# A change to a kernel

A Trainium2 kernel in Tile. Each change is traced through the code before it is run; then its result is given, and at the end why.

## The reference

~~~python
import math
import jax, jax.numpy as jnp
from jax import lax
import numpy as np
D_MODEL = 1024
BATCH = 1
SEQ = 1024
DEPTH = 2
N_A_LAYERS = DEPTH // 2
N_B_LAYERS = DEPTH - N_A_LAYERS
GLA_HEADS = 4
GLA_DK = D_MODEL // 2
GLA_DV = D_MODEL
GLA_HK = GLA_DK // GLA_HEADS
GLA_HV = GLA_DV // GLA_HEADS
GLA_GATE_RANK = 16
GLA_GATE_NORM = 16.0
GLA_CHUNK = 64
DIFF_HEADS = 8
DIFF_HD = D_MODEL // (2 * DIFF_HEADS)
DIFF_VD = 2 * DIFF_HD
DIFF_QK = DIFF_HEADS * 2 * DIFF_HD
DIFF_V = DIFF_HEADS * DIFF_VD
Q_BLOCK = 128
ROPE_THETA = 10000.0
D_FF = 2816
CONV_WIDTH = 3
EPS = 1e-6
kernel_name = 'yoco_gla_diffattn_convffn'
def rmsnorm(x, w):
    xf = x.astype(jnp.float32)
    y = xf * lax.rsqrt(jnp.mean(xf * xf, axis=-1, keepdims=True) + EPS)
    return (y * w.astype(jnp.float32)).astype(x.dtype)
def rope_tables(seq):
    pos = jnp.arange(seq, dtype=jnp.float32)
    inv = ROPE_THETA ** (-jnp.arange(0, DIFF_HD, 2, dtype=jnp.float32) / DIFF_HD)
    f = pos[:, None] * inv[None, :]
    emb = jnp.concatenate([f, f], axis=-1)
    return jnp.cos(emb), jnp.sin(emb)
def apply_rope(x, cos, sin):
    c = cos[None, :, None, None, :]
    s = sin[None, :, None, None, :]
    x1, x2 = jnp.split(x, 2, axis=-1)
    rot = jnp.concatenate([-x2, x1], axis=-1)
    return (x.astype(jnp.float32) * c + rot.astype(jnp.float32) * s).astype(x.dtype)
def gla_mix(h, w_qkvg, w_gk1, w_gk2, b_gk, onorm_w, w_o):
    B, S, _ = h.shape
    C = GLA_CHUNK
    N = S // C
    proj = h @ w_qkvg
    q, k, v, g = jnp.split(proj, [GLA_DK, 2 * GLA_DK, 2 * GLA_DK + GLA_DV], axis=-1)
    gk = jax.nn.log_sigmoid(((h @ w_gk1) @ w_gk2 + b_gk).astype(jnp.float32)) / GLA_GATE_NORM
    def heads_k(t):
        return t.astype(jnp.float32).reshape(B, N, C, GLA_HEADS, GLA_HK).transpose(0, 3, 1, 2, 4)
    q = heads_k(q) * (GLA_HK ** -0.5)
    k = heads_k(k)
    gk = heads_k(gk)
    v = v.astype(jnp.float32).reshape(B, N, C, GLA_HEADS, GLA_HV).transpose(0, 3, 1, 2, 4)
    b = jnp.cumsum(gk, axis=3)
    b_last = b[:, :, :, -1:, :]
    q_in = q * jnp.exp(b)
    k_in = k * jnp.exp(-b)
    k_end = k * jnp.exp(b_last - b)
    causal = jnp.tril(jnp.ones((C, C), dtype=bool))
    scores = jnp.einsum('bhncd,bhnjd->bhncj', q_in, k_in)
    scores = jnp.where(causal, scores, 0.0)
    o_intra = jnp.einsum('bhncj,bhnje->bhnce', scores, v)
    contrib = jnp.einsum('bhncd,bhnce->bhnde', k_end, v)
    decay = jnp.exp(b_last[:, :, :, 0, :])
    def step(state, inp):
        d, c = inp
        return d[..., None] * state + c, state
    init = jnp.zeros((B, GLA_HEADS, GLA_HK, GLA_HV), jnp.float32)
    _, s_prev = lax.scan(step, init, (jnp.moveaxis(decay, 2, 0), jnp.moveaxis(contrib, 2, 0)))
    s_prev = jnp.moveaxis(s_prev, 0, 2)
    o_inter = jnp.einsum('bhncd,bhnde->bhnce', q_in, s_prev)
    o = (o_intra + o_inter).transpose(0, 2, 3, 1, 4).reshape(B, S, GLA_HEADS, GLA_HV)
    o = rmsnorm(o.astype(h.dtype), onorm_w).reshape(B, S, GLA_DV)
    o = o * jax.nn.silu(g)
    return o @ w_o
def shared_kv(h, kv_norm_w, w_kv, cos, sin):
    B, S, _ = h.shape
    kv = rmsnorm(h, kv_norm_w) @ w_kv
    k, v = jnp.split(kv, [DIFF_QK], axis=-1)
    k = apply_rope(k.reshape(B, S, DIFF_HEADS, 2, DIFF_HD), cos, sin)
    v = v.reshape(B, S, DIFF_HEADS, DIFF_VD)
    return k, v
def diff_attn(h, k_sh, v_sh, w_q, lam_p, subln_w, w_o, lam_init, cos, sin):
    B, S, _ = h.shape
    q = apply_rope((h @ w_q).reshape(B, S, DIFF_HEADS, 2, DIFF_HD), cos, sin)
    lp = lam_p.astype(jnp.float32)
    lam = jnp.exp(jnp.sum(lp[0] * lp[1])) - jnp.exp(jnp.sum(lp[2] * lp[3])) + lam_init
    nqb = S // Q_BLOCK
    qb = jnp.moveaxis(q.reshape(B, nqb, Q_BLOCK, DIFF_HEADS, 2, DIFF_HD), 1, 0)
    kpos = jnp.arange(S)
    scale = DIFF_HD ** -0.5
    def block(args):
        qblk, i = args
        s = jnp.einsum('bqhcd,bkhcd->bhcqk', qblk, k_sh).astype(jnp.float32) * scale
        qpos = i * Q_BLOCK + jnp.arange(Q_BLOCK)
        mask = kpos[None, :] <= qpos[:, None]
        s = jnp.where(mask[None, None, None], s, -jnp.inf)
        p = jax.nn.softmax(s, axis=-1)
        a = p[:, :, 0] - lam * p[:, :, 1]
        return jnp.einsum('bhqk,bkhe->bqhe', a.astype(v_sh.dtype), v_sh)
    o = lax.map(block, (qb, jnp.arange(nqb)))
    o = jnp.moveaxis(o, 0, 1).reshape(B, S, DIFF_HEADS, DIFF_VD)
    o = rmsnorm(o, subln_w) * (1.0 - lam_init)
    return o.reshape(B, S, DIFF_V) @ w_o
def conv_ffn(h, w_in, conv_w, conv_b, w_out):
    S = h.shape[1]
    u = h @ w_in
    up = jnp.pad(u, ((0, 0), (CONV_WIDTH - 1, 0), (0, 0)))
    c = sum(up[:, j:j + S, :] * conv_w[j] for j in range(CONV_WIDTH)) + conv_b
    a, g = jnp.split(c, 2, axis=-1)
    return (jax.nn.silu(g) * a) @ w_out
def setup_inputs(seed: int = 0) -> dict:
    key = jax.random.key(seed)
    ks = jax.random.split(key, 24)
    def nrm(k, shape, scale):
        return jax.random.normal(k, shape, jnp.float32) * scale
    def gain(k, shape):
        return 1.0 + 0.02 * jax.random.normal(k, shape, jnp.float32)
    D = D_MODEL
    return {
        'x': nrm(ks[0], (BATCH, SEQ, D), 1.0),
        'attn_norm_w': gain(ks[1], (DEPTH, D)),
        'ffn_norm_w': gain(ks[2], (DEPTH, D)),
        'gla_w_qkvg': nrm(ks[3], (N_A_LAYERS, D, 2 * GLA_DK + 2 * GLA_DV), D ** -0.5),
        'gla_w_gk1': nrm(ks[4], (N_A_LAYERS, D, GLA_GATE_RANK), D ** -0.5),
        'gla_w_gk2': nrm(ks[5], (N_A_LAYERS, GLA_GATE_RANK, GLA_DK), GLA_GATE_RANK ** -0.5),
        'gla_b_gk': nrm(ks[6], (N_A_LAYERS, GLA_DK), 0.1),
        'gla_onorm_w': gain(ks[7], (N_A_LAYERS, GLA_HV)),
        'gla_w_o': nrm(ks[8], (N_A_LAYERS, GLA_DV, D), GLA_DV ** -0.5),
        'kv_norm_w': gain(ks[9], (D,)),
        'w_kv': nrm(ks[10], (D, DIFF_QK + DIFF_V), D ** -0.5),
        'diff_w_q': nrm(ks[11], (N_B_LAYERS, D, DIFF_QK), D ** -0.5),
        'diff_lambda': nrm(ks[12], (N_B_LAYERS, 4, DIFF_HD), 0.1),
        'diff_subln_w': gain(ks[13], (N_B_LAYERS, DIFF_VD)),
        'diff_w_o': nrm(ks[14], (N_B_LAYERS, DIFF_V, D), DIFF_V ** -0.5),
        'ffn_w_in': nrm(ks[15], (DEPTH, D, 2 * D_FF), D ** -0.5),
        'ffn_conv_w': nrm(ks[16], (DEPTH, CONV_WIDTH, 2 * D_FF), CONV_WIDTH ** -0.5),
        'ffn_conv_b': nrm(ks[17], (DEPTH, 2 * D_FF), 0.02),
        'ffn_w_out': nrm(ks[18], (DEPTH, D_FF, D), D_FF ** -0.5),
        'final_norm_w': gain(ks[19], (D,)),
    }
def reference(x, attn_norm_w, ffn_norm_w, gla_w_qkvg, gla_w_gk1, gla_w_gk2, gla_b_gk, gla_onorm_w, gla_w_o,
              kv_norm_w, w_kv, diff_w_q, diff_lambda, diff_subln_w, diff_w_o,
              ffn_w_in, ffn_conv_w, ffn_conv_b, ffn_w_out, final_norm_w):
    S = x.shape[1]
    cos, sin = rope_tables(S)
    h = x
    k_sh = None
    v_sh = None
    for l in range(DEPTH):
        if l == N_A_LAYERS:
            k_sh, v_sh = shared_kv(h, kv_norm_w, w_kv, cos, sin)
        a_in = rmsnorm(h, attn_norm_w[l])
        if l < N_A_LAYERS:
            h = h + gla_mix(a_in, gla_w_qkvg[l], gla_w_gk1[l], gla_w_gk2[l], gla_b_gk[l], gla_onorm_w[l], gla_w_o[l])
        else:
            j = l - N_A_LAYERS
            lam_init = 0.8 - 0.6 * math.exp(-0.3 * l)
            h = h + diff_attn(a_in, k_sh, v_sh, diff_w_q[j], diff_lambda[j], diff_subln_w[j], diff_w_o[j], lam_init, cos, sin)
        h = h + conv_ffn(rmsnorm(h, ffn_norm_w[l]), ffn_w_in[l], ffn_conv_w[l], ffn_conv_b[l], ffn_w_out[l])
    return rmsnorm(h, final_norm_w)
_drawn_inputs = setup_inputs
def setup_inputs(seed=0):
    import zlib
    import numpy as np
    out = dict(_drawn_inputs(seed))
    spreads = {}
    factors = {'ffn_norm_w': 2.716,
     'gla_onorm_w': 3.798,
     'kv_norm_w': 3.954,
     'diff_subln_w': 5.78,
     'final_norm_w': 2.83}
    for name, (base, spread) in spreads.items():
        noise = np.random.default_rng([zlib.crc32(name.encode()), seed]).standard_normal(out[name].shape)
        drawn = base * np.exp(spread * noise) if base else spread * noise
        out[name] = __import__('jax').numpy.asarray(drawn.astype(out[name].dtype))
    for name, factor in factors.items():
        out[name] = (out[name] * factor).astype(out[name].dtype)
    return out
~~~

## The kernel

This version passes the check below. Parts that the changes do not touch are left out, as marked.

~~~python
import math
from collections import deque
from contextlib import ExitStack
import concourse.bass as bass
import concourse.tile as tile
from concourse import mybir
from concourse._compat import with_exitstack
F32 = mybir.dt.float32
F32R = mybir.dt.float32r
BF16 = mybir.dt.bfloat16
AF = mybir.ActivationFunctionType
ALU = mybir.AluOpType
AX = mybir.AxisListType
P = 128
S = 1024
D = 1024
ND = D // P
NB = S // P
HALF = 512
EPS = 1e-6
GH, GK, GV, GR = 4, 128, 256, 16
AH, HD, VD = 8, 64, 128
DFF = 2816
NF = DFF // P
NSLOT = 44
T256 = 7
WIN = 6
LASTF = 4
VGP = 4
OGP = 4
LAM_INIT = 0.8 - 0.6 * math.exp(-0.3 * 1)
NEG = -3.0e38
# ... lines 33 to 59 left out
):
    nc = tc.nc
    PE, ACT, DVE, POOL = nc.tensor, nc.scalar, nc.vector, nc.gpsimd
    const = ctx.enter_context(tc.tile_pool(name="const", bufs=1))
    up = ctx.enter_context(tc.tile_pool(name="up", bufs=NSLOT))
    sm = ctx.enter_context(tc.tile_pool(name="sm", bufs=3))
    pp = ctx.enter_context(tc.tile_pool(name="pp", bufs=8, space=bass.MemoryType.PSUM))
    dram = ctx.enter_context(tc.tile_pool(name="dram", bufs=1, space=bass.MemoryType.DRAM))
    count = [0]
    def uid(s):
        count[0] += 1
        return f"{s}_{count[0]}"
    def U(name, dt=F32):
        return up.tile([P, 1026], dt, tag="u", name=uid(name))[:, 0:1024]
    def rawtile(name):
        return up.tile([P, 1024], F32, tag="raw", name=uid(name), bufs=4)
    def PS(name):
        return pp.tile([P, 512], F32, tag="p", name=uid(name))
    def H(hf):
        return slice(hf * HALF, (hf + 1) * HALF)
    def tt(eng, o, a, b, op):
        eng.tensor_tensor(out=o, in0=a, in1=b, op=op)
    def stt(eng, o, a, s, b, op0, op1):
        eng.scalar_tensor_tensor(out=o, in0=a, scalar=s, in1=b, op0=op0, op1=op1)
    def lo_of(eng, lo, x, hi, scale=1.0):
        stt(eng, lo, x, scale, hi.bitcast(F32), ALU.mult, ALU.subtract)
    ctx.enter_context(tc.manual_schedule(engines={PE.engine, ACT.engine, nc.sync.engine}))
    ACT.preload_act_table_set("natural_log_exp_and_others")
    gains_sb = const.tile([P, 6, ND], F32, name="gains_sb")
    nc.sync.dma_start(gains_sb, gains.rearrange("p (g d) -> p g d", g=6))
    ones = const.tile([P, P], F32, name="ones")
    POOL.memset(ones, 1.0)
    nhalf = const.tile([P, NB], F32, name="nhalf")
    POOL.memset(nhalf, -0.5)
    def gain(g, d):
        return gains_sb[:, g, d:d + 1]
# ... lines 96 to 103 left out
    def plan_ffn(l):
        for i in range(NF):
            plan.append((w_in[l, i], w_in[l, NF + i], "pair"))
        for hf in range(2):
            for f in range(NF):
                plan.append((w_out[l, f], None))
    plan_ffn(0)
    def plan_v(c):
        for j in range(4):
            plan.append((w_v[c * 4 + j], (G_KV, 2 * j, 2)))
# ... lines 114 to 120 left out
    plan_ffn(1)
    loaded, ready = deque(), deque()
    nxt, pair, first = [0], [], [True]
    LOADS, AHEAD, WENG = 3, 2, DVE
    def emit_load():
        src, *g = plan[nxt[0]]
        nxt[0] += 1
        raw = rawtile("raw")
        nc.sync.dma_start(raw, src)
        if g[-1] == "pair":
            raw = raw, rawtile("raw")
            nc.sync.dma_start(raw[1], g[0])
        loaded.append((raw, g[-1]))
    def emit_split(eng=None):
# ... lines 135 to 138 left out
        if not loaded:
            emit_load()
        raw, g = loaded.popleft()
        if g == "pair":
            pair.append(pieces(*raw, first[0]))
# ... lines 144 to 159 left out
    def halves(x, name, eng=None):
        t = U(name, F32R)
        ACT.activation(t[:, H(0)], x, AF.Copy)
        if eng is POOL:
            tt(POOL, t[:, H(1)], x, t[:, H(0)].bitcast(F32), ALU.subtract)
        else:
            lo_of(DVE, t[:, H(1)], x, t[:, H(0)])
        return t
# ... lines 168 to 186 left out
    def emit_piece():
        ready.append(next(pair[0]))
    def prefetch(n, eng=None):
        while len(ready) < n and (pair or loaded or nxt[0] < len(plan)):
            emit_split(eng)
        while nxt[0] < len(plan) and (not loaded if plan[nxt[0]][-1] == "pair" else
                                      len(loaded) + len(ready) < max(n, LOADS)):
            emit_load()
    def take():
        prefetch(1)
        r = ready.popleft()
        prefetch(AHEAD)
        return r
    def proj_half(w, X, hf, ps=None, ks=range(ND)):
        wh, wl = (t.rearrange("p (k n) -> p k n", k=ND) for t in w)
        o = PS("pf") if ps is None else ps
        for k in ks:
            xh, xl = X[k]
            PE.matmul(o, wh[:, k], xh[:, H(hf)], start=(k == 0), stop=False)
            PE.matmul(o, wl[:, k], xh[:, H(hf)], start=False, stop=False)
            PE.matmul(o, wh[:, k], xl[:, H(hf)], start=False, stop=(k == ND - 1))
        return o
    def proj_F(w, X):
        return [proj_half(w, X, hf) for hf in range(2)]
    def rsqrt_small(y, ssq_ps, n, width, eps=None):
        m = sm.tile([P, NB], F32, tag="rs_m", name=uid("rs_m"))[:, 0:width]
        t = sm.tile([P, NB], F32, tag="rs_t", name=uid("rs_t"))[:, 0:width]
        y0 = sm.tile([P, NB], F32, tag="rs_y", name=uid("rs_y"))[:, 0:width]
# ... lines 215 to 221 left out
        DVE.tensor_scalar(out=t, in0=t, scalar1=-0.5, scalar2=1.5, op0=ALU.mult, op1=ALU.add)
        tt(DVE, y, y0, t, ALU.mult)
    def bcast_rows(col8, hf):
        ps = PS("rb")
        for b in range(4):
            c = col8[:, 4 * hf + b:4 * hf + b + 1]
            PE.matmul(ps[:, b * P:(b + 1) * P], c.broadcast_to([P, P]), ident, start=True, stop=True)
        return ps
    def split(x, scale=1.0, eng=DVE):
        xh = U("xh", F32R)
        xl = U("xl", F32R)
        ACT.activation(xh, x, AF.Copy, scale=scale)
        if eng is POOL:
            tt(POOL, xl, x, xh.bitcast(F32), ALU.subtract)
        else:
            lo_of(DVE, xl, x, xh, scale)
        return xh, xl
    class Norm:
        pool_adds = ND - 1
        def __init__(self, g=None, want_split=True):
            self.X, self.n, self.g, self.want = [], 0, g, want_split
        def add(self, x):
            d = self.n
            self.n += 1
            if self.want:
                self.X.append(split(x, scale=1.0 if self.g is None else gain(self.g, d)))
            if d == 0:
                self.acc = U("ssq")
                ACT.activation(self.acc, x, AF.Square)
            else:
                sq = U("sq")
                ACT.activation(sq, x, AF.Square)
                tt(POOL if d < self.pool_adds else DVE, self.acc, self.acc, sq, ALU.add)
        def finish1(self):
            st = PS("st")
            for b in range(NB):
                PE.matmul(st[:, b:b + 1], self.acc[:, b * P:(b + 1) * P], ones[:, 0:1], start=True, stop=True)
            self.rtok = sm.tile([P, NB], F32, tag="rtok", name=uid("rtok"), bufs=2)
            rsqrt_small(self.rtok, st[:, 0:NB], D, NB)
        def finish2(self):
            self.rbc = U("rbc")
            for hf in range(2):
                DVE.tensor_copy(self.rbc[:, H(hf)], bcast_rows(self.rtok, hf))
    class Wide(Norm):
        pool_adds = ND // 2
        def __init__(self, g, hs):
            super().__init__(g, False)
            self.hs, self.xs, self.f = hs, [], {q: [] for q in ("11", "21", "22", "t1", "t2", "t3", "t4")}
# ... lines 270 to 293 left out
    class Late:
        def __init__(self, g=None):
            self.g, self.X = g, []
            self.acc = U("ssq")
            self.rtok = sm.tile([P, NB], F32, tag="rtok", name=uid("rtok"), bufs=2)
            self.rbc = U("rbc")
# ... lines 300 to 315 left out
        def finish1(self, hf):
            st = PS("st")
            for b in range(4):
                c = hf * HALF + b * P
                PE.matmul(st[:, b:b + 1], self.acc[:, c:c + P], ones[:, 0:1], start=True, stop=True)
            rsqrt_small(self.rtok[:, 4 * hf:4 * hf + 4], st[:, 0:4], D, 4)
        def finish2(self, hf):
            DVE.tensor_copy(self.rbc[:, H(hf)], bcast_rows(self.rtok, hf))
            if self.g is None:
                return
            for d in range(ND):
                o = self.X[d][:, H(hf)]
                tt(POOL if d % 3 == 2 else DVE, o, o, self.rbc[:, H(hf)], ALU.mult)
                nc.sync.dma_start(out[d][:, H(hf)], o)
    hs = [[dram.tile([P, S], F32, name=f"hs{l}_{d}") for d in range(ND)] for l in range(2)]
    md = [[dram.tile([P, 2, S], F32, name=f"md{l}_{j}") for j in range(NF // 2)] for l in range(2)]
# ... lines 332 to 338 left out
    X = nm.X
    tps = proj_F(take(), X)
    ident = const.tile([P, P], F32, name="ident")
# ... lines 342 to 347 left out
    bgk_sb = const.tile([P, GH], F32, name="bgk_sb")
# ... lines 349 to 353 left out
    def blocks(t):
        return t.rearrange("p (b t) -> p b t", t=P)
    class Decay:
        def __init__(self, hd):
            self.hd = hd
        def gate(self):
            bias = bgk_sb[:, self.hd:self.hd + 1]
            ab = U("ab")
            self.mn = U("mn")
            for hf in range(2):
                gp = PS("gp")
                PE.matmul(gp, g2h[:, self.hd * P:(self.hd + 1) * P], T[:, H(hf)], start=True, stop=True)
                ACT.activation(ab[:, H(hf)], gp, AF.Abs, bias=bias)
                DVE.tensor_scalar(out=self.mn[:, H(hf)], in0=gp, scalar1=bias, scalar2=0.0, op0=ALU.add, op1=ALU.min)
            ACT.activation(ab, ab, AF.Exp, scale=-1.0)
            ACT.activation(ab, ab, AF.Ln, bias=1.0)
            tt(POOL, self.mn, self.mn, ab, ALU.subtract)
        def scan(self):
            b = self.b = U("b")
            for n in range(NB):
                tk = slice(n * P, (n + 1) * P)
                DVE.tensor_tensor_scan(out=b[:, tk], data0=ones, data1=self.mn[:, tk], initial=0.0,
                                       op0=ALU.mult, op1=ALU.add)
            self.dm = U("dm")
            tt(POOL, blocks(self.dm), blocks(b), blocks(b)[:, :, 63:64].broadcast_to([P, NB, P]), ALU.subtract)
        def exps(self):
            self.ep = U("ep")
            ACT.activation(self.ep, self.dm, AF.Exp, scale=inv)
            ACT.activation(self.dm, self.dm, AF.Exp, scale=-inv)
            ACT.activation(self.b, self.b, AF.Exp, scale=inv)
            self.dec = sm.tile([P, NB], F32, tag="dec", name=uid("dec"), bufs=2)
            DVE.tensor_copy(self.dec, blocks(self.b)[:, :, P - 1])
    class Head:
        def __init__(self, hd):
            self.hd = hd
            self.V = [U("v"), U("v")]
            self.W = [U("wg"), U("wg")]
            self.og, self.a, self.ssq = {}, {}, {}
            self.st = None
        def q(self, hf):
            if hf == 0:
                self.w = take()
                self.qps = []
            self.qps.append(proj_half(self.w, X, hf))
        def q_out(self):
            self.qr = U("qr")
            for hf in range(2):
                tt(DVE, self.qr[:, H(hf)], self.qps[hf], nm.rbc[:, H(hf)], ALU.mult)
        def k(self, hf):
            if hf == 0:
                self.w = take()
                self.kps = []
            else:
                prefetch(VGP)
            self.kps.append(proj_half(self.w, X, hf))
        def k_out(self):
            self.km = U("kr")
            for hf in range(2):
                tt(DVE, self.km[:, H(hf)], self.kps[hf], nm.rbc[:, H(hf)], ALU.mult)
            del self.kps, self.qps, self.w
        def decayed(self, dk):
            self.dec = dk.dec
            tt(DVE, self.km, self.km, dk.dm, ALU.mult)
            self.qm = U("qm")
            stt(DVE, self.qm, self.qr, qscale, dk.ep, ALU.mult, ALU.mult)
            self.ke = U("ke")
            tt(POOL, blocks(self.ke), blocks(self.km), blocks(dk.ep)[:, :, P - 1:P].broadcast_to([P, NB, P]), ALU.mult)
            stt(DVE, self.qr, self.qr, qscale, dk.b, ALU.mult, ALU.mult)
            self.qi = self.qr
        def vg(self, n):
# ... lines 424 to 441 left out
            sg = sm.tile([P, GV], F32, tag="t256", name=uid("sg"), bufs=T256)
# ... lines 443 to 447 left out
        def scores(self, n):
# ... lines 449 to 453 left out
            sc = sm.tile([P, P], F32, tag="t128", name=uid("sc"), bufs=5)
            ACT.activation(sc, wk[:, 0:P], AF.Copy)
            POOL.affine_select(out=sc, in_=sc, pattern=[[1, P]], compare_op=ALU.is_ge, fill=0.0, base=0,
                               channel_multiplier=-1)
            ket = None
            if n < NB - 1:
                ket = sm.tile([P, P], F32, tag="t128", name=uid("ket"), bufs=5)
                DVE.tensor_copy(ket, wk[:, P:2 * P])
            self.a[n] = sc, ket, wk
        def outputs(self, n):
# ... lines 464 to 475 left out
            if n < NB - 1:
                s = sm.tile([P, GV], F32, tag="t256", name=uid("state"), bufs=T256)
# ... lines 478 to 482 left out
            if i == 0:
                self.ssq[j] = sm.tile([P, NB], F32, tag="ossq", name=uid("ossq"), bufs=2)
            junk = sm.tile([P, GV], F32, tag="t256", name=uid("junk"), bufs=T256)
# ... lines 486 to 488 left out
        def norm(self, j):
            ro = sm.tile([P, NB], F32, tag="ro", name=uid("ro"), bufs=2)
            rsqrt_small(ro[:, 0:4], self.ssq[j][:, 0:4], GV, 4)
            for i in range(4):
                w = self.W[j][:, i * GV:(i + 1) * GV]
                ACT.activation(w, w, AF.Copy, scale=ro[:, i:i + 1])
        def turn(self, j):
            og = self.og[j] = U("og")
            for e in range(2):
                tp = PS("tp")
                for i in range(4):
                    PE.transpose(tp[:, i * P:(i + 1) * P], self.W[j][:, i * GV + e * P:i * GV + (e + 1) * P], ident)
                DVE.tensor_copy(og[:, H(e)], tp)
    od = [dram.tile([P, 2, S], F32, name=f"od{i}") for i in range(GH - 1)]
    def spill(hd, head, j):
        if hd < GH - 1:
            nc.sync.dma_start(od[hd][:, :, H(j)], head.og.pop(j).rearrange("p (e t) -> p e t", e=2))
    decs = [Decay(hd) for hd in range(GH)]
    hds = [None] * GH
    def begin(hd):
        hds[hd] = Head(hd)
    side = {}
    def after(hd, u, f, *a):
        side.setdefault(12 * hd + u, []).append((f, a))
    def gate_rank():
        tf = U("tf")
        for hf in range(2):
            tt(DVE, tf[:, H(hf)], tps[hf], nm.rbc[:, H(hf)], ALU.mult)
        ACT.activation(T, tf, AF.Copy)
        lo_of(DVE, T[32:64], tf[32:64], T[32:64])
    T = U("T", F32R)
# ... lines 520 to 527 left out
        def call(name, *a, hd=hd):
            getattr(hds[hd], name)(*a)
# ... lines 530 to 544 left out
    O = []
    def og_load(k):
        t = rawtile("ogr")
        nc.sync.dma_start(t, od[k // 2][:, k % 2])
        O.append(split(t))
    for k in range(OGP):
        after(GH - 1, 12 - OGP + k, og_load, k)
    def run_side(u):
        for f, a in side.pop(u, ()):
            f(*a)
# ... lines 555 to 595 left out
    cv = const.tile([P, 2, 2 * NF, 4], F32, name="cv")
    nc.sync.dma_start(cv, conv.rearrange("p (l f c) -> p l f c", l=2, c=4))
    def ffn(l, nm, g):
        nonlocal AHEAD
        F = nm.f
# ... lines 601 to 610 left out
            elif n == 2:
                tt(DVE, g2 if i == 0 else a1, o, a1, ALU.add)
            elif n == 3:
                tt(DVE, g1, o, a2, ALU.add)
            elif n == 4:
                tt(DVE, g2, o, g1, ALU.add)
                tt(DVE, a2, o, a2, ALU.add)
            elif n == 5:
                tt(DVE, g1, o, g1, ALU.add)
                tt(POOL, ug[:, 2:2 + S], ug[:, 2:2 + S], nm.rbc, ALU.mult)
            else:
                tt(DVE, a2, o, a2, ALU.add)
                tt(POOL, ua[:, 2:2 + S], ua[:, 2:2 + S], nm.rbc, ALU.mult)
        def product(i, n):
            if n == 0:
                ut = [up.tile([P, 1026], F32, tag="u", name=uid("u")) for _ in range(2)]
                for t in ut:
                    POOL.memset(t[:, 0:2], 0.0)
                up_tiles[i] = ut
            w = take()
            o = PS("pf")
            fs = F[("11", "t2", "21", "t3", "t1", "t4", "22")[n]]
            for k in range(ND // 2):
                wh, wl = w[:, k * P:(k + 1) * P], w[:, HALF + k * P:HALF + (k + 1) * P]
                xh, xl = fs[k][:, H(0)], fs[k][:, H(1)]
                PE.matmul(o, wh, xh, start=(k == 0), stop=False)
                PE.matmul(o, wl, xh, start=False, stop=False)
                PE.matmul(o, wh, xl, start=False, stop=(k == ND // 2 - 1))
            return o
        def conv_tile(f, ut):
            c = U("c")
            ACT.activation(c, ut[:, 2:2 + S], AF.Identity, scale=cv[:, l, f, 2:3], bias=cv[:, l, f, 3:4])
            stt(DVE, c, ut[:, 1:1 + S], cv[:, l, f, 1:2], c, ALU.mult, ALU.add)
            stt(DVE, c, ut[:, 0:S], cv[:, l, f, 0:1], c, ALU.mult, ALU.add)
            return c
        ca = {}
        def conv_a(i):
            ca[i] = conv_tile(i, up_tiles[i][0])
            up_tiles[i][0] = None
        def conv_g(i):
            gt = conv_tile(NF + i, up_tiles.pop(i)[1])
            ACT.activation(gt, gt, AF.Silu)
            a = ca.pop(i)
            tt(DVE, a, a, gt, ALU.mult)
            nc.sync.dma_start(md[l][i // 2][:, i % 2], a)
        acc, mp, ws, mraw = {}, {}, {}, deque()
        def load_m(q):
            r = rawtile("mr")
            hf, j = divmod(q, NF // 2)
            nc.sync.dma_start(r.rearrange("p (a t) -> p a t", a=2), md[l][j][:, :, H(hf)])
            mraw.append(r)
        def split_m(q):
            r = mraw.popleft()
            hf, j = divmod(q, NF // 2)
            for e in range(2):
                mp[hf, 2 * j + e] = halves(r[:, H(e)], "mp")
        def unit(hf, f, d):
            if d not in acc:
                acc[d] = PS("out")
            wh, wl = ws[f]
            wd = slice(d * P, (d + 1) * P)
            mh, ml = mp[hf, f][:, H(0)], mp[hf, f][:, H(1)]
            PE.matmul(acc[d], wh[:, wd], mh, start=(f == 0), stop=False)
            PE.matmul(acc[d], wl[:, wd], mh, start=False, stop=False)
            PE.matmul(acc[d], wh[:, wd], ml, start=False, stop=(f == NF - 1))
        AHEAD = WIN
        for i in range(NF):
            for n in range(7) if i else (0, 2, 1, 3, 4, 5, 6):
                if i == NF - 1:
                    AHEAD = max(2, WIN - 1 - n)
                    if n == 4:
                        load_m(0)
                    if n == 6:
                        load_m(1)
                        split_m(0)
                mid(i, n, product(i, n))
                if i == 0 and n == 1:
                    nm.finish1()
                if i == 0 and n == 4:
                    nm.finish2()
                if i > 0 and n == 2:
                    conv_a(i - 1)
                if i > 0 and n == 3:
                    conv_g(i - 1)
        F.clear()
        sink, ht = Late(g), []
        for hf in range(2):
            for f in range(NF):
                ws[f] = take()
                q = hf * NF + f
                if q % 2 == 0:
                    if q // 2 + 2 < NF:
                        load_m(q // 2 + 2)
                    if q // 2 + 1 < NF:
                        split_m(q // 2 + 1)
                if q == 1:
                    conv_a(NF - 1)
                    conv_g(NF - 1)
                if 4 <= q < 4 + ND:
                    t = U("h")
                    nc.sync.dma_start(t, hs[l][f - 4])
                    ht.append(t)
                if hf == 1 and f == 0:
                    for d in range(4):
                        unit(1, 0, d)
                    sink.finish1(0)
                    for d in range(4, 7):
                        unit(1, 0, d)
                elif hf == 1 and f == 1:
                    for d in range(7):
                        unit(1, 1, d)
                    sink.finish2(0)
                    for e in range(2):
                        unit(1, e, 7)
                        del ws[e], mp[1, e]
                elif f < NF - LASTF:
                    for d in range(ND):
                        unit(hf, f, d)
                    del ws[f], mp[hf, f]
            for d in range(ND):
                if hf == 1 and d in (2, 4):
                    prefetch(2 + d // 2)
                for f in range(NF - LASTF, NF):
                    unit(hf, f, d)
                x = ht[d][:, H(hf)]
                tt(DVE, x, acc.pop(d), x, ALU.add)
                sink.add(d, hf, ht[d])
            for f in range(NF - LASTF, NF):
                del ws[f], mp[hf, f]
        return sink
    nkv = ffn(0, nf, None)
    first[0] = True
    AHEAD = 2
    lp = U("lp")[:, 0:4 * HD].rearrange("p (a d) -> p a d", a=4)
    nc.sync.dma_start(lp, lam_p.rearrange("p (a d) -> p a d", a=4))
    sub_sb = const.tile([P, 1], F32, name="sub_sb")
    nc.sync.dma_start(sub_sb, subln)
    maskb = const.tile([P, P], BF16, name="maskb")
    identb = const.tile([P, P], BF16, name="identb")
    DVE.tensor_copy(identb, ident)
    mraw = U("mraw")[:, 0:P]
    nc.sync.dma_start(mraw, maskb_t)
    DVE.tensor_copy(maskb, mraw)
    X = nkv.X
    ls = sm.tile([P, 2], F32, tag="ls", name="ls", bufs=1)
    lj = U("lj")[:, 0:2 * HD].rearrange("p (a d) -> p a d", a=2)
    for j in range(2):
        tt(DVE, lj[:, j], lp[:, 2 * j], lp[:, 2 * j + 1], ALU.mult)
    DVE.tensor_reduce(out=ls, in_=lj, axis=AX.X, op=ALU.add)
    le = sm.tile([P, 2], F32, tag="le", name="le", bufs=1)
    ACT.activation(le, ls, AF.Exp)
    nlam = const.tile([P, 1], F32, name="nlam")
    tt(DVE, nlam, le[:, 1:2], le[:, 0:1], ALU.subtract)
    DVE.tensor_scalar(out=nlam, in0=nlam, scalar1=-LAM_INIT, scalar2=None, op0=ALU.add)
    sub_w = const.tile([P, 1], F32, name="sub_w")
    DVE.tensor_scalar(out=sub_w, in0=sub_sb, scalar1=1.0 - LAM_INIT, scalar2=None, op0=ALU.mult)
    vd = [dram.tile([NB, P, 512], F32, name=f"vd{c}") for c in range(2)]
    kd = [dram.tile([P, S], F32, name=f"kd{i}") for i in range(AH)]
    qd = [dram.tile([P, S], F32, name=f"qd{i}") for i in range(AH)]
    def v_block(c, n, ws):
        vp = PS("vp")
        tk = slice(n * P, (n + 1) * P)
        for k in range(ND):
            xh, xl = X[k]
            wh = ws[k // 2][0][:, H(k % 2)]
            wl = ws[k // 2][1][:, H(k % 2)]
            PE.matmul(vp, xh[:, tk], wh, start=(k == 0), stop=False)
            PE.matmul(vp, xh[:, tk], wl, start=False, stop=False)
            PE.matmul(vp, xl[:, tk], wh, start=False, stop=(k == ND - 1))
        return vp
    def v_out(c, n, vp):
        vt = U("vt")[:, 0:512]
        ACT.activation(vt, vp, AF.Copy, scale=nkv.rtok[:, n:n + 1])
        nc.sync.dma_start(vd[c][n], vt)
    vws = {}
    def v_unit(c, n):
        if n == 0:
            vws[c] = [take() for _ in range(4)]
        vp = v_block(c, n, vws[c])
        if n == NB - 1:
            del vws[c]
        return vp
    pend = []
    for c in range(2):
        for n in range(NB):
            pend.append((c, n, v_unit(c, n)))
            if n >= 4:
                prefetch(n - 3 if c == 0 else 2)
            if c == 0 and n == 0:
                nkv.finish1(1)
            if c == 0 and n == 2:
                nkv.finish2(1)
            v_out(*pend.pop(0))
    del pend
    cosr = U("cosr")
    sinr = U("sinr")
    nc.sync.dma_start(cosr, cos_t)
    nc.sync.dma_start(sinr, sin_t)
    tt(POOL, cosr, cosr, nkv.rbc, ALU.mult)
    tt(POOL, sinr, sinr, nkv.rbc, ALU.mult)
    rp = {}
    def rope_unit(dst, sc, hf, part):
        if hf == 0 and part == 0:
            rp["w"] = take()
            rp["xsb"] = U("xsb")
            rp["y"] = U("y")
        xsb, y = rp["xsb"], rp["y"]
        ps = rp["ps"] = proj_half(rp["w"], X, hf, rp["ps"] if part else None, range(4 * part, 4 * part + 4))
        if part == 0:
            return
        ACT.activation(xsb[:, H(hf)], ps, AF.Copy, scale=sc)
        stt(DVE, y[:, H(hf)], ps, sc, cosr[:, H(hf)], ALU.mult, ALU.mult)
        if hf == 0:
            return
        rp.clear()
        xw = U("xw")
        for q in range(2):
            nc.sync.dma_start(xw[q * HD:(q + 1) * HD], xsb[HD - q * HD:P - q * HD])
        tt(POOL, xw, xw, sinr, ALU.mult)
        tt(DVE, y, y, xw, ALU.add)
        nc.sync.dma_start(dst, y)
    def kq_units(hh):
        return [(rope_unit, dst, sc, hf, part) for dst, sc in ((kd[hh], 1.0), (qd[hh], HD ** -0.5))
                for hf in range(2) for part in range(2)]
    class Attn:
        def __init__(self, hh):
            self.KS, self.q, self.qb = [], [], {}
            self.p, self.ah, self.al, self.sp, self.sq = {}, {}, {}, {}, {}
            self.hh, self.raw, self.vraw = hh, deque(), deque()
        def load(self, j):
            if j < 2:
                r = U("q2")
                self.q.append(r)
            else:
                r = rawtile("st")
                (self.raw if j < 4 else self.vraw).append(r)
            if j < 4:
                src = (qd, kd)[j // 2][self.hh].rearrange("(a c r) s -> c a r s", a=2, c=2)[j % 2]
                nc.sync.dma_start(r[0:HD], src)
                nc.sync.dma_start(r[HD:P], src)
            else:
                e = (self.hh % 4) * VD
                nc.sync.dma_start(r.rearrange("p (b e) -> p b e", e=VD),
                                  vd[self.hh // 4].rearrange("b p e -> p b e")[:, :, e:e + VD])
        def k_stack(self):
            r = self.raw.popleft()
            hi = U("sh", F32R)
            ACT.activation(hi, r, AF.Copy)
            lo_of(DVE, hi[HD:P], r[HD:P], hi[HD:P])
            self.KS.append(hi)
        def v_split(self):
            self.vh, self.vl = split(self.vraw.popleft(), eng=POOL)
        def q_split(self, i):
            qs = slice(i * P, (i + 1) * P)
            qh = sm.tile([P, 2 * P], F32R, tag="t256", name=uid("qh"), bufs=T256)
            ql = sm.tile([P, 2 * P], F32R, tag="t256", name=uid("ql"), bufs=T256)
            for c in range(2):
                o = slice(c * P, (c + 1) * P)
                ACT.activation(qh[:, o], self.q[c][:, qs], AF.Copy)
                tt(POOL, ql[:, o], self.q[c][:, qs], qh[:, o].bitcast(F32), ALU.subtract)
            self.qb[i] = qh, ql
        def begin(self):
            self.osb = U("osb")
            self.ss = sm.tile([P, NB], F32, tag="ss", name=uid("ss"), bufs=2)
            self.s2 = sm.tile([P, NB], F32, tag="s2", name=uid("s2"), bufs=2)
        def scores(self, i):
            L = (i + 1) * P
            qh, ql = self.qb.pop(i)
            nch = 2 if L > HALF else 1
            self.sp[i] = sps = [], []
            for c in range(2):
                for t in range(nch):
                    sp = PS("sp")
                    sps[c].append(sp)
                    l = min(L - t * HALF, HALF)
                    n = max(l, 256)
                    ks = self.KS[c][:, t * HALF:t * HALF + n]
                    diag = t == nch - 1
                    PE.matmul(sp[:, 0:n], qh[:, c * P:(c + 1) * P], ks, start=True, stop=False)
                    PE.matmul(sp[:, 0:n], ql[:, c * P:(c + 1) * P], ks, start=False, stop=not diag)
                    if diag:
                        PE.matmul(sp[:, l - P:l], identb, maskb, start=False, stop=True)
        def weights(self, i):
            L = (i + 1) * P
            sps = self.sp.pop(i)
            mx = sm.tile([P, 2, 2], F32, tag="mx", name=uid("mx"))
            sums = sm.tile([P, 2, 2], F32, tag="sums", name=uid("sums"))
            if L <= HALF:
                e = U("e")
                es = [e[:, H(0)], e[:, H(1)]]
            else:
                es = [U("e"), U("e")]
            for c in range(2):
                for t, sp in enumerate(sps[c]):
                    DVE.reduce_max(mx[:, c, t:t + 1], sp[:, 0:min(L - t * HALF, HALF)], axis=AX.X, negate=True)
                if L > HALF:
                    tt(DVE, mx[:, c, 0:1], mx[:, c, 0:1], mx[:, c, 1:2], ALU.min)
                for t, sp in enumerate(sps[c]):
                    l = min(L - t * HALF, HALF)
                    ACT.activation(es[c][:, t * HALF:t * HALF + l], sp[:, 0:l], AF.Exp, bias=mx[:, c, 0:1],
                                   accum_out=sums[:, c, t:t + 1])
            self.p[i] = es, sums
        def combine(self, i):
            L = (i + 1) * P
            es, sums = self.p[i]
            if L > HALF:
                tt(DVE, sums[:, :, 0], sums[:, :, 0], sums[:, :, 1], ALU.add)
            rc = sm.tile([P, 2], F32, tag="rc", name=uid("rc"))
            DVE.reciprocal(rc[:, 0:1], sums[:, 1, 0:1])
            stt(DVE, rc[:, 1:2], sums[:, 0, 0:1], nlam, rc[:, 0:1], ALU.mult, ALU.mult)
            stt(DVE, es[0][:, 0:L], es[1][:, 0:L], rc[:, 1:2], es[0][:, 0:L], ALU.mult, ALU.add)
            stt(DVE, self.s2[:, i:i + 1], sums[:, 0, 0:1], EPS, sums[:, 0, 0:1], ALU.mult, ALU.mult)
        def turn(self, i):
            p, j = divmod(i, 2)
            if j == 0:
                nt = (2 * p + 2 + 3) // 4
                self.ah[p] = [U("ah", F32R) for _ in range(nt)]
                self.al[p] = [U("al", F32R) for _ in range(nt)]
                c0 = ((2 * p + 1) % 4) * 256
                for t in (self.ah[p][-1], self.al[p][-1]):
                    POOL.memset(t[:, c0:c0 + P].bitcast(F32), 0.0)
            a = self.p.pop(i)[0][0]
            for t in range((i + 4) // 4):
                nbk = min(4, i + 1 - 4 * t)
                tp = PS("tp")
                for b in range(nbk):
                    kb = 4 * t + b
                    PE.transpose(tp[:, b * P:(b + 1) * P], a[:, kb * P:(kb + 1) * P], ident)
                src = tp[:, 0:nbk * P].rearrange("p (b q) -> p b q", q=P)
                dh = self.ah[p][t].rearrange("p (b q) -> p b q", q=256)[:, 0:nbk, j * P:(j + 1) * P]
                dl = self.al[p][t].rearrange("p (b q) -> p b q", q=256)[:, 0:nbk, j * P:(j + 1) * P]
                ACT.activation(dh, src, AF.Copy)
                lo_of(DVE, dl, src, dh)
        def values(self, p):
            pv = PS("pv")
            nk = 2 * p + 2
            ah, al = self.ah.pop(p), self.al.pop(p)
            for kb in range(nk):
                t, c0 = kb // 4, (kb % 4) * 256
                vs = slice(kb * VD, (kb + 1) * VD)
                PE.matmul(pv[:, 0:256], self.vh[:, vs], ah[t][:, c0:c0 + 256], start=(kb == 0), stop=False)
                PE.matmul(pv[:, 0:256], self.vl[:, vs], ah[t][:, c0:c0 + 256], start=False, stop=False)
                PE.matmul(pv[:, 0:256], self.vh[:, vs], al[t][:, c0:c0 + 256], start=False, stop=(kb == nk - 1))
            sq = sm.tile([P, 256], F32, tag="t256", name=uid("osq"), bufs=T256)
            ACT.activation(sq, pv[:, 0:256], AF.Square)
            ACT.activation(self.osb[:, p * 256:(p + 1) * 256], pv[:, 0:256], AF.Copy)
            self.sq[p] = sq
        def squares(self, p):
            st = PS("sv")
            sq = self.sq.pop(p)
            for j in range(2):
                PE.matmul(st[:, j:j + 1], sq[:, j * P:(j + 1) * P], ones[:, 0:1], start=True, stop=True)
            DVE.tensor_copy(self.ss[:, 2 * p:2 * p + 2], st[:, 0:2])
        def norm(self):
            self.ro = sm.tile([P, NB], F32, tag="ro", name=uid("ro"), bufs=2)
            rsqrt_small(self.ro, self.ss, VD, NB, self.s2)
        def finish(self):
            for hf in range(2):
                stt(DVE, self.osb[:, H(hf)], self.osb[:, H(hf)], sub_w, bcast_rows(self.ro, hf), ALU.mult, ALU.mult)
    osp = [dram.tile([P, S], F32, name=f"osp{i}") for i in range(AH - 2)]
    h, on, wdo = [], [], {}
    n1 = Wide(G_FFN1, hs[1])
    def residual(d):
        t = U("h")
        tt(DVE, t, X[d][0].bitcast(F32), X[d][1].bitcast(F32), ALU.add)
        X[d] = None
        h.append(t)
    osr = deque()
    def o_load(q):
        t = U("osr")
        nc.sync.dma_start(t, osp[q])
        osr.append(t)
    def o_split():
        on.append(split(osr.popleft()))
    def wo_unit(g, d, hf, ks=range(4)):
        if (g, d // 2) not in wdo:
            wdo[g, d // 2] = take() + ([None] * 4,)
        wh, wl, ops = wdo[g, d // 2]
        u = d % 2 * 2 + hf
        if ops[u] is None:
            ops[u] = PS("dwo")
        o = ops[u]
        sl = H(hf)
        for k in ks:
            wd = slice(k * 2 * P + d % 2 * P, k * 2 * P + d % 2 * P + P)
            a, b = on[4 * g + k]
            PE.matmul(o, wh[:, wd], a[:, sl], start=(k == 0), stop=False)
            PE.matmul(o, wl[:, wd], a[:, sl], start=False, stop=False)
            PE.matmul(o, wh[:, wd], b[:, sl], start=False, stop=(k == 3))
        if 3 not in ks:
            return
        tt(DVE, h[d][:, sl], o, h[d][:, sl], ALU.add)
        if hf == 1:
            if g == 1:
                n1.add(h[d])
                h[d] = None
            if d % 2 == 1:
                del wdo[g, d // 2]
            if d == ND - 1:
                on[4 * g:4 * g + 4] = [None] * 4
    steps = AH * NB
    AHEAD, LOADS = 1, 2
    heads = {0: Attn(0)}
    todo = {0: [(heads[0].load, 4)], 7: [(heads[0].load, 2), (heads[0].load, 3)], 10: [(heads[0].k_stack,)],
            11: [(heads[0].k_stack,), (heads[0].load, 0), (heads[0].load, 1)], 9: [(heads[0].v_split,)],
            14: [(heads[0].q_split, 0)], 15: [(heads[0].q_split, 1)]}
    for j, (f, *args) in enumerate(kq_units(0) + kq_units(1)):
        f(*args)
        for e, *x in todo.get(j, ()):
            e(*x)
    WENG = POOL
    fill = {s: [] for s in range(-2, steps)}
    def spread(units, s0, s1):
        n = s1 - s0 + 1
        for s in range(n):
            fill[s0 + s] += units[len(units) * s // n:len(units) * (s + 1) // n]
    spread([u for a in range(2, AH) for u in kq_units(a)], -2, 49)
    spread([(residual, d) for d in range(ND)], 50, 53)
    spread([(o_load, q) for q in range(4)], 50, 51)
    spread([(o_split,) for q in range(4)], 52, 53)
    spread([(o_load, q) for q in (4, 5)], steps - 4, steps - 3)
    spread([(wo_unit, 0, d, hf) for d in range(ND) for hf in range(2)], 54, steps - 1)
    for s in range(-2, steps + 5):
        a, i = divmod(s + 2, NB)
        if a < AH:
            hd = heads[a]
            if i == 0:
                hd.begin()
            hd.scores(i)
        b, j = divmod(s - 1, NB)
        if 0 <= s - 1 < steps and j % 2 == 1:
            heads[b].values(j // 2)
        b, j = divmod(s, NB)
        if 0 <= s < steps:
            heads[b].turn(j)
        if 0 <= s + 1 < steps:
            heads[(s + 1) // NB].combine((s + 1) % NB)
        if a < AH:
            hd.weights(i)
            if i == 1 and a > 0:
                hd.v_split()
            if i < NB - 2:
                hd.q_split(i + 2)
            if a + 1 < AH:
                if i == 3:
                    heads[a + 1] = Attn(a + 1)
                    heads[a + 1].load(2)
                    heads[a + 1].load(3)
                if i == 4:
                    heads[a + 1].load(0)
                    heads[a + 1].load(1)
                if i in (5, 6):
                    heads[a + 1].k_stack()
                if i >= 6:
                    heads[a + 1].q_split(i - 6)
                if i == 7:
                    heads[a + 1].load(4)
        for f, *args in fill.pop(s, ()):
            f(*args)
        if 0 <= s - 2 < steps:
            b, j = divmod(s - 2, NB)
            if j % 2 == 1:
                heads[b].squares(j // 2)
            if j == NB - 1:
                heads[b].norm()
        if 0 <= s - 4 < steps:
            b, j = divmod(s - 4, NB)
            if j == NB - 1:
                hd = heads.pop(b)
                hd.finish()
                if b < AH - 2:
                    nc.sync.dma_start(osp[b], hd.osb)
                elif b == AH - 2:
                    last = [split(hd.osb, eng=POOL)]
                else:
                    last.append(split(hd.osb))
        if s == steps - 1:
            AHEAD, LOADS, WENG = 2, 3, DVE
            o_split()
            o_split()
            on.append(last[0])
        if s >= steps:
            for hf in range(2):
                if s < steps + 2:
                    wo_unit(1, s - steps, hf, range(3))
    on.append(last[1])
    for d in range(ND):
        for hf in range(2):
            wo_unit(1, d, hf, range(3 if d < 2 else 0, 4))
    fin = ffn(1, n1, G_FINAL)
    fin.finish1(1)
    fin.finish2(1)
def _layout(inputs):
    import numpy as np
    f = {k: np.asarray(v) for k, v in inputs.items()}
    a = {}
    c = np.ascontiguousarray
    a["xT"] = c(f["x"][0].T.reshape(ND, P, S))
    def pd(v):
        return v.reshape(-1, P).T
    a["gains"] = c(np.concatenate([pd(f["attn_norm_w"][0]), pd(f["ffn_norm_w"][0]), pd(f["ffn_norm_w"][1]),
                                   pd(f["kv_norm_w"]), pd(f["attn_norm_w"][1]), pd(f["final_norm_w"])], axis=1))
    def kt(w, k0=0, nk=ND):
        return w.reshape(ND, P, -1)[k0:k0 + nk].transpose(1, 0, 2).reshape(P, -1)
    g1 = f["gla_w_gk1"][0]
    pad = np.zeros((D, P), np.float32)
    for r in (0, 32, 64):
        pad[:, r:r + GR] = g1
    a["gk1"] = c(kt(pad))
    g2 = f["gla_w_gk2"][0]
    pad = np.zeros((P, GH * GK), np.float32)
    for r in (0, 32, 64):
        pad[r:r + GR] = g2
    a["gk2"] = c(pad)
    a["bgk"] = c(f["gla_b_gk"][0].reshape(GH, P).T)
    a["onorm"] = c(np.broadcast_to(f["gla_onorm_w"][0][None], (P, GV)))
    w = f["gla_w_qkvg"][0]
    ch = []
    for hd in range(GH):
        ch.append(kt(w[:, hd * GK:(hd + 1) * GK]))
        ch.append(kt(w[:, 512 + hd * GK:512 + (hd + 1) * GK]))
        vg = np.concatenate([w[:, 1024 + hd * GV:1024 + (hd + 1) * GV], w[:, 2048 + hd * GV:2048 + (hd + 1) * GV]], axis=1)
        for j in range(4):
            ch.append(kt(vg, 2 * j, 2))
    a["w_gla"] = c(np.stack(ch))
    def cols(w):
        return c(np.stack([kt(w[:, i * P:(i + 1) * P]) for i in range(w.shape[1] // P)]))
    a["w_go"] = cols(f["gla_w_o"][0])
    a["w_in"] = c(np.stack([cols(f["ffn_w_in"][l]) for l in range(2)]))
    cw = np.concatenate([f["ffn_conv_w"], f["ffn_conv_b"][:, None]], axis=1)
    a["conv"] = c(cw.reshape(2, 4, 2 * NF, P).transpose(3, 0, 2, 1).reshape(P, -1))
    a["w_out"] = c(f["ffn_w_out"].reshape(2, NF, P, D))
    wkv = f["w_kv"]
    a["w_v"] = c(np.stack([kt(wkv[:, 1024 + g * 512:1024 + (g + 1) * 512], 2 * j, 2) for g in range(2) for j in range(4)]))
    def rope_cols(w):
        return cols(w.reshape(D, AH, 2, 2, HD // 2).transpose(0, 1, 3, 2, 4).reshape(D, D))
    a["w_k"] = rope_cols(wkv[:, :1024])
    a["w_q"] = rope_cols(f["diff_w_q"][0])
    a["lam_p"] = c(np.broadcast_to(f["diff_lambda"][0].reshape(1, -1), (P, 4 * HD)))
    a["subln"] = c(f["diff_subln_w"][0][:, None])
    a["w_do"] = c(f["diff_w_o"][0].reshape(2, 4, P, ND // 2, 2 * P).transpose(0, 3, 2, 1, 4).reshape(ND, P, D))
    freq = (10000.0 ** (-np.arange(0, HD, 2, dtype=np.float64) / HD)).astype(np.float32)
    ang = (np.arange(S, dtype=np.float32)[None, :] * freq[:, None]).astype(np.float64)
    co = np.cos(ang).astype(np.float32)
    si = np.sin(ang).astype(np.float32)
    a["cos_t"] = c(np.concatenate([co, co, co, co]))
    a["sin_t"] = c(np.concatenate([-si, -si, si, si]))
    a["ident_t"] = np.eye(P, dtype=np.float32)
    a["maskb_t"] = np.where(np.arange(P)[None, :] > np.arange(P)[:, None], np.float32(NEG), np.float32(0)).astype(np.float32)
    return a
_INS = ["xT", "gains", "gk1", "gk2", "bgk", "onorm", "w_gla", "w_go", "w_in", "conv", "w_out", "w_v", "w_k", "w_q",
        "lam_p", "subln", "w_do", "cos_t", "sin_t", "ident_t", "maskb_t"]
def kernel(**inputs):
    import numpy as np
    import concourse.bacc as _bacc
    from concourse.bass_utils import run_bass_kernel_spmd as _run
    a = _layout(inputs)
    nc = _bacc.Bacc("TRN2", target_bir_lowering=False, num_devices=1)
    arrays, args = {}, []
    for name in _INS:
        arrays[f"in_{name}"] = a[name]
        args.append(nc.dram_tensor(f"in_{name}", a[name].shape, mybir.dt.from_np(a[name].dtype),
                                   kind="ExternalInput").ap())
    args.append(nc.dram_tensor("out_0", (ND, P, S), F32, kind="ExternalOutput").ap())
    with tile.TileContext(nc) as tc:
        trunk(tc, *args)
    r = _run(nc, [arrays], core_ids=[0])
    o = np.asarray(r.results[0]["out_0"])
    return np.ascontiguousarray(o.reshape(D, S).T)[None]
~~~

## The check

Each version is built for the chip and then run in the instruction-level simulator with its race detector on. The run must end, and the outputs must be finite and agree with the reference within bounds. A version can fail by a data race, a semaphore race, a deadlock, NaN or inf, wrong values, a read of memory that it has not written, or a refusal by the build. The simulator fills memory that was never written with NaN and refuses most reads of bytes that still belong to an earlier tile. Tile gives a tile its slot at its first write; tiles of one tag take their slots in the order in which the code first writes them, while other ready work may be reordered; a deadlock over slots is found when the kernel is built. The race detector takes semaphore waits and drains, with what follows from them, as order. Queue order serves between TensorE's matmuls and transposes, except in the row-tile case below; on another engine it does not order a compute instruction's write after an earlier compute instruction's read, whatever the distance. It also counts as data races, when nothing orders them, two engines on one PSUM bank and 32-partition quadrant, reads included; two matmuls from different row tiles of one tiling mode into one bank and quadrant; and two Pool instructions in which different Q7 cores both read or both write the same 16 partitions, the cores being counted from each operand's start partition. A wait on an engine's compute instruction covers its earlier compute instructions. Most reads of SBUF or PSUM bytes last written under another tensor's name are refused, padding included.

## Change 1, to the kernel above

~~~diff
--- before.py
+++ after.py
@@ -808,8 +808,15 @@
     nc.sync.dma_start(sinr, sin_t)
     tt(POOL, cosr, cosr, nkv.rbc, ALU.mult)
     tt(POOL, sinr, sinr, nkv.rbc, ALU.mult)
-    rp = {}
+    rp, tails = {}, deque()
+    def rope_end():
+        while tails:
+            dst, y, xw = tails.popleft()
+            tt(POOL, xw, xw, sinr, ALU.mult)
+            tt(DVE, y, y, xw, ALU.add)
+            nc.sync.dma_start(dst, y)
     def rope_unit(dst, sc, hf, part):
+        rope_end()
         if hf == 0 and part == 0:
             rp["w"] = take()
             rp["xsb"] = U("xsb")
@@ -826,9 +833,7 @@
         xw = U("xw")
         for q in range(2):
             nc.sync.dma_start(xw[q * HD:(q + 1) * HD], xsb[HD - q * HD:P - q * HD])
-        tt(POOL, xw, xw, sinr, ALU.mult)
-        tt(DVE, y, y, xw, ALU.add)
-        nc.sync.dma_start(dst, y)
+        tails.append((dst, y, xw))
     def kq_units(hh):
         return [(rope_unit, dst, sc, hf, part) for dst, sc in ((kd[hh], 1.0), (qd[hh], HD ** -0.5))
                 for hf in range(2) for part in range(2)]
@@ -1011,8 +1016,8 @@
     steps = AH * NB
     AHEAD, LOADS = 1, 2
     heads = {0: Attn(0)}
-    todo = {0: [(heads[0].load, 4)], 7: [(heads[0].load, 2), (heads[0].load, 3)], 10: [(heads[0].k_stack,)],
-            11: [(heads[0].k_stack,), (heads[0].load, 0), (heads[0].load, 1)], 9: [(heads[0].v_split,)],
+    todo = {0: [(heads[0].load, 4)], 6: [(heads[0].load, 2), (heads[0].load, 3)], 8: [(heads[0].k_stack,)],
+            9: [(heads[0].k_stack,), (heads[0].v_split,)], 10: [(heads[0].load, 0), (heads[0].load, 1)],
             14: [(heads[0].q_split, 0)], 15: [(heads[0].q_split, 1)]}
     for j, (f, *args) in enumerate(kq_units(0) + kq_units(1)):
         f(*args)
@@ -1025,6 +1030,7 @@
         for s in range(n):
             fill[s0 + s] += units[len(units) * s // n:len(units) * (s + 1) // n]
     spread([u for a in range(2, AH) for u in kq_units(a)], -2, 49)
+    fill[49].append((rope_end,))
     spread([(residual, d) for d in range(ND)], 50, 53)
     spread([(o_load, q) for q in range(4)], 50, 51)
     spread([(o_split,) for q in range(4)], 52, 53)
~~~

### Trace

1. The diff in order.
   - Hunk 1: `rp, tails = {}, deque()` and the new `rope_end`, which holds the Pool multiply by `sinr`, the DVE add into `y` and the DRAM store to `dst`. `rope_unit` now calls `rope_end()` first. Tag "u", DRAM tiles `kd[i]` and `qd[i]`.
   - Hunk 2: the last unit of each group of four issues only the two swap DMAs into `xw`, then appends `(dst, y, xw)` to `tails`.
   - Hunk 3: `todo` moves `load(2)`, `load(3)` from 7 to 6, the `k_stack` calls to 8 and 9, and `load(0)`, `load(1)` from 11 to 10.
   - Hunk 4: `fill[49].append((rope_end,))` after the rope units have been spread.

2. Operands of `rope_end`. They are the three instructions removed from `rope_unit`, unaltered: `xw`, `sinr`, `y` are SBUF tiles on all 128 partitions, starting at partition 0. Pool touches no PSUM here. The matmuls and PSUM tiles in `rope_unit` are unaltered. `dst`, `y`, `xw` are captured as a tuple before reuse, and `rp.clear()` drops only the dictionary's references. No binding fault.

3. Does the swap DMA still precede the multiply? `xw` is written by both `nc.sync.dma_start(xw[q * HD:(q + 1) * HD], ...)`, q = 0, 1, which cover partitions 0..63 and 64..127. `rope_end` reads `xw` later in code, and Tile derives the wait from that read after write. The Trainium skill's DMA page says that a dependent access needs the first DMA's full completion semaphore, and a tracked dependency supplies it. This closes.

4. The opening loop, j = 0..15, runs the unit first and then `todo[j]`.
   - j = 3 finishes `kd[0]`'s arithmetic up to `xw`; j = 4 begins with `rope_end`, which stores `kd[0]`. `load(2)`, `load(3)` at j = 6 read it two units later.
   - j = 7 appends `qd[0]`; j = 8 stores it; `load(0)`, `load(1)` at j = 10 come after.
   - `k_stack` at 8 and 9 pops the two tiles loaded at 6. `v_split` at 9 pops the tile loaded at 0.
   - j = 11 appends `kd[1]`, stored at 12. j = 15 appends `qd[1]`, still pending when the loop ends.

   The retimed `todo` entries are consistent with the deferral.

5. Who stores `qd[1]`? The spread has 48 units (heads 2..7, eight each) over s = -2..49, so n = 52. Step index m receives units `48*m//52` up to `48*(m+1)//52`. Index 0 receives none; index 1 receives unit 0, at s = -1, whose `rope_end` stores `qd[1]`. `heads[1].load(0)` is at a = 0, i = 4, that is s = 2. In order.

6. Question: for later heads, does the tail still reach DRAM before the head's loads? Head hh = a+1 loads K at `i == 3`, step index 8hh-5, and Q at `i == 4`, step index 8hh-4 (index = s+2). Within a step these loads stand above `for f, *args in fill.pop(s, ())`, so a tail must be in a strictly earlier step.

   Head hh owns units 8(hh-2) to 8(hh-2)+7. Its K tail now runs in unit 8(hh-2)+4. Its Q tail runs in unit 8(hh-1), the next head's first unit.

7. K tails. Head 2: unit 4 is in index 5 (48*5//52 = 4, 48*6//52 = 5), load at index 11. Head 6: unit 36 is in index 40 (48*40//52 = 36, 48*41//52 = 37), load at 43. Head 7: unit 44 is in index 48 (44 to 45), load at 51. All in order.

8. Q tails, with the unit that runs `rope_end`:
   - Head 2: unit 8, index 9 (432//52 = 8, 480//52 = 9); load at 12. In order.
   - Head 3: unit 16, index 18 (864//52 = 16, 912//52 = 17); load at 20. In order.
   - Head 4: unit 24, index 27 (1296//52 = 24, 1344//52 = 25); load at 28. In order, by one step.
   - Head 5: unit 32, index 35 (1680//52 = 32, 1728//52 = 33); load at 36. In order, by one step.
   - Head 6: unit 40, index 44 (2112//52 = 40, 2160//52 = 41); load at 8*6-4 = 44. The same step.

9. Head 6 in full. Index 44 is s = 42, where `divmod(44, 8)` gives a = 5, i = 4. The body executes `heads[a + 1].load(0)` and `load(1)` for head 6; each takes `src` from `qd[6]` through `(qd, kd)[j // 2][self.hh]` and starts two DMAs into `r[0:HD]` and `r[HD:P]`. Only afterwards does `fill.pop(42)` call `rope_unit` for unit 40, whose first line runs `rope_end` and issues `nc.sync.dma_start(dst, y)` with dst = `qd[6]`.

   Could another call drain the deque earlier? Unit 39, which appends the tail, is in index 43 (2064//52 = 39, 2112//52 = 40), s = 41, and is that step's only unit. Its own `rope_end()` runs at its start, before the append. No further `rope_end` is called before s = 42's loads. The explicit drain is in `fill[49]` alone.

   In the former code unit 39 itself stored `qd[6]` at index 43, one step before the load; the deferral spends exactly that step.

10. Could Tile reorder to save it? Dependencies come from code order: the load is recorded before any write of `qd[6]`. A later write gives write after read, which orders the store behind the load. There is no earlier writer: `qd[6]` is its own DRAM tile, `qd{i}`, and units 36..39 are the only producers of its data. The load therefore reads a tile without contents.

11. Remaining places. Head 7's Q: unit 47 is in index 51 (2448//52 = 47, 2496//52 = 48), s = 49. The appended `rope_end` follows it in the same list, and the load is at index 52. The explicit drain closes head 7 and leaves `tails` empty. `sinr` keeps its last reader at s = 49.

    Slots: `y` and `xw` stay live up to the next unit, so tag "u" carries up to two more of its 44 slots across a step boundary. `pieces` is left out, so the total cannot be formed; nothing is claimed from it.

12. Weighing. The certain fault, on every schedule, is the read of `qd[6]` at s = 42 ahead of its only store. Tracked order makes it no race; it is a read of bytes never written. NaN would be its consequence, and a refusal by the build over an unwritten tile is a lesser possibility. The forecast is a read of unwritten memory.

Verdict before the run: it reads memory that it has not written, or goes out of bounds (chance of passing: 3 in 100).

### Result

The version produced NaN or inf.

~~~text
NonfiniteError: qd6_8456 has 65536 nan elements, 100%
~~~

## Trying a fix

Steps 9 and 10 found this: `qd6_8456` is `qd[6]`, and the 65536 NaN elements are the 64 by 1024 half one load DMA reads. The store must precede `load(0)`; draining `tails` there keeps every other deferral, and no other head has the slip.

~~~diff
--- before.py
+++ after.py
@@ -1064,4 +1064,5 @@
                     heads[a + 1].load(3)
                 if i == 4:
+                    rope_end()
                     heads[a + 1].load(0)
                     heads[a + 1].load(1)
~~~

At s = 42 the store of `qd[6]` now comes before both loads, so Tile orders them as read after write. At the other `i == 4` steps `tails` is empty. No tile is added, and `y` and `xw` end their use earlier. The remaining risk is a slot wait from the sync queue's new order, or a fault behind the NaN; both look small, since the build already completed. Chance of passing: 92 in 100.

The patched version passed the check.

The run confirms that draining `tails` ahead of head 6's Q loads removes the NaN and that this version builds; the patched version was not run on a chip. The patch cures the fault. It gives up only the wait of `qd[6]`'s tail for unit 40: the tail still follows unit 39 by part of a step, and the other tails keep their places. The code shows no other load that needs mending.

## Why change 1 failed

The deciding rule is that a read sees only a producer written before it in the code; it follows from Tile's tracking of accesses in code order, and the NaN fill is the check's. Before the change, the last unit of a Q group issued its own store, which for head 6 was a step ahead of the load. A chip would be harmed: the code itself issues the read before the only store, so head 6 would use stale DRAM (not run).

The trace in hindsight. The forecast had the fault right, though the check reported it as NaN, and step 9, which holds, decided it.

The result settles step 12's lesser doubt: the build did not refuse the unwritten tile, and the fault showed as NaN, the consequence named there. Step 11 left the "u" slot total open because `pieces` is left out; the failing version was built and reached the simulator, so its slots did not deadlock. The patched version passed, so no second fault was hidden behind the NaN.

To carry over. When a store is deferred to the next call of a unit that a spread schedules, compute for every consumer the step of that next call, and check that it lies before the load in code order, including which comes first within a shared step.
